# A change to a kernel

A Trainium2 kernel in raw Bass. Each change is traced through the code before it is run; then its result is given, and at the end why.

## The inputs

From the reference program:

~~~python
D_MODEL = 1024
BATCH = 1
SEQ = 1024
DEPTH = 1
GRID_W = 64
CTX_LEN = 256
HEAD_DIM = 64
A_HEADS = 8
A_KV_HEADS = 2
A_WINDOW = 128
A_BLOCK = 128
B_HEADS = 8
NA_MAX_KH = 8
NA_KW = 16
NA_ROW_BLOCK = 2
A_WIDTH = A_HEADS * HEAD_DIM
A_KV_WIDTH = A_KV_HEADS * HEAD_DIM
B_WIDTH = B_HEADS * HEAD_DIM
MIX_WIDTH = A_WIDTH + B_WIDTH
IN_COLS = A_WIDTH + 2 * A_KV_WIDTH + 3 * B_WIDTH
FFN_HIDDEN = -(-8 * D_MODEL // (3 * 256)) * 256
N_MOD = 6
ROPE_BASE = 10000.0
EPS = 1e-6
CHUNK = 64
N_MIXERS = 4
GLA_HEADS = 4
GLA_DK = (D_MODEL // 2) // GLA_HEADS
GLA_DV = D_MODEL // GLA_HEADS
GLA_GATE_RANK = 16
GLA_TAU = 16.0
GLA_IN = 2 * GLA_HEADS * GLA_DK + 2 * GLA_HEADS * GLA_DV + GLA_GATE_RANK
POOL_WINDOWS = (2, 4, 8, 16)
POOL_GROUPS = len(POOL_WINDOWS)
POOL_GW = D_MODEL // POOL_GROUPS
SSD_DINNER = 2 * D_MODEL
SSD_HEADDIM = 64
SSD_HEADS = SSD_DINNER // SSD_HEADDIM
SSD_GROUPS = 4
SSD_HPG = SSD_HEADS // SSD_GROUPS
SSD_STATE = 128
SSD_CONV = 4
SB_HEADS = 16
def setup_inputs(seed=0):
    out = dict(first_inputs(seed))
    for name, value in second_inputs(seed + 1).items():
        if name != "x":
            out[name + "_2"] = value
    return out
def setup_inputs(seed=0):
    import zlib
    import numpy as np
    out = dict(_drawn_inputs(seed))
    spreads = {}
    factors = {'norm1_g': 3.813,
     'qn_a': 8.0,
     'kn_a': 8.0,
     'sink_a': 8.0,
     'qn_b': 8.0,
     'kn_b': 8.0,
     'rpb_b': 8.0,
     'on_a': 3.027,
     'on_b': 3.03,
     'ffn_norm_w_2': 4.519,
     'final_norm_w_2': 2.851,
     'gla_norm_w_2': 5.305,
     'ffn_conv_b_2': 4.504}
    for name, (base, spread) in spreads.items():
        noise = np.random.default_rng([zlib.crc32(name.encode()), seed]).standard_normal(out[name].shape)
        drawn = base * np.exp(spread * noise) if base else spread * noise
        out[name] = __import__('jax').numpy.asarray(drawn.astype(out[name].dtype))
    for name, factor in factors.items():
        out[name] = (out[name] * factor).astype(out[name].dtype)
    return out
~~~

## The kernel

This version passes the check below. Parts that the changes do not touch are left out, as marked.

~~~python
from contextlib import ExitStack
import numpy as np
import concourse.bass as bass
from concourse import mybir
F = mybir.dt.float32
R = mybir.dt.float32r
BF = mybir.dt.bfloat16
ALU = mybir.AluOpType
ACT = mybir.ActivationFunctionType
AX = mybir.AxisListType.X
KB = 1024
BIG = 1.0e30
C_ID, C_ONE, C_BLK, C_PERM, C_SUF, C_DV, C_ML, C_MR = [128 * i for i in range(8)]
C_IND = 1024
C_EPS = 1026
C_N = 1032
# ... lines 17 to 22 left out
NPAIR, NSLAB, NHID = 22, 44, 22
# ... lines 24 to 30 left out
DNG = [4, 2, 4, 4, 4, 4]
# ... lines 32 to 51 left out
        self.sem, self.at, self.n = sem, {}, 0
    def mark(self, event):
        self.n += 1
        assert self.at.setdefault(event, self.n) == self.n, event
        return self.sem, 1
    def __call__(self, event):
        return self.sem, self.at[event]
class Landing:
    def __init__(self, sems, per=1):
        self.sems, self.per = sems, per
    def inc(self, n):
        return self.sems[n % len(self.sems)], 16
# ... lines 64 to 67 left out
        self.n, self.i, self.of, self.back, self.held = n, 0, {}, [[] for _ in range(n)], None
# ... lines 69 to 75 left out
        self.of[name], self.back[j] = j, list(back)
# ... lines 77 to 90 left out
def slab_of(kind, m=0):
    return PLAN.index((kind, m))
def slab_src(T, s):
    kind, m = PLAN[s]
# ... lines 95 to 101 left out
UNITS = [("k", 0, True)] + [("k", m, False) for m in range(4)] + [("q", m, True) for m in range(4)]
UNITS += [("v", m, False) for m in range(5)] + [("q", m, False) for m in range(4)]
NU = len(UNITS)
ROPED, VALUES = 8, 13
TURNS = [_u for _u in range(NU) if UNITS[_u][2]]
# ... lines 107 to 133 left out
def build(nc, T, out):
    o = 16512
    def at(name, off, shape, dt):
        return nc.alloc_sbuf_tensor_at(name, shape, dt, offset=off)
    cst = at("cst", o, [128, C_N], F); o += C_N * 4
# ... lines 139 to 153 left out
    A_RAW, A_W = o, o + 12 * KB
# ... lines 155 to 157 left out
    AH = o
# ... lines 159 to 162 left out
    wb_at = [A_W, A_W + 4 * KB, A_W + 8 * KB, A_W + 12 * KB, V + 44 * KB, V + 48 * KB]
# ... lines 164 to 178 left out
    ID = cst[:, C_ID:C_ID + 128]
    EPS = cst[:, C_EPS:C_EPS + 1]
    ONE = cst[:, C_ONE:C_ONE + 128]
    P_QB, P_KA, P_KB, P_V = U, U + 16 * KB, U + 21 * KB, U + 41 * KB
    P_QA, P_CS = U + 66 * KB, U + 82 * KB
    P_SQ, P_RS, P_RP = U + 90 * KB, U + 95 * KB, U + 100 * KB
# ... lines 185 to 194 left out
    qa = at("qa", P_QA, [128, 4, 1024], F)
    cs = at("cs", P_CS, [128, 2, 1024], F)
    sq = at("sq", P_SQ, [128, 1280], F)
    rs = at("rs", P_RS, [128, 1280], F)
# ... lines 199 to 204 stand in the diff
    pt = at("pt", AH + 11 * KB, [128, 2, 2, 7, 128], R)
    qs = [at(f"qs{z}", a, [128, 1024], R) for z, a in enumerate([A_W, AH + 25 * KB])]
    qx = at("qx", A_W + 8 * KB, [128, 1024], R)
    kh = [at(f"kh{z}", a, [128, 1280], R) for z, a in enumerate([A_RAW, AH + 29 * KB])]
    kl = [at(f"kl{z}", a, [128, 1280], R) for z, a in enumerate([A_RAW + 5 * KB, AH + 41 * KB])]
    osq = at("osq", AH + 62 * KB, [128, 512], F)
    ii = at("ii", AH + 39 * KB, [128, 64], F)
# ... lines 212 to 249 left out
    with ExitStack() as ctx:
        S = [ctx.enter_context(nc.psum_tensor(f"S{i}", [128, 1024], F)) for i in range(3)]
# ... lines 252 to 261 left out
        l_x, l_raw, l_mod, l_mr, l_bias = (landing("l_" + n, k) for n, k in
                                           (("x", 8), ("raw", 3), ("mod", 4), ("mr", 3), ("bias", 2)))
# ... lines 264 to 268 left out
        made, summed, turned = signal("made"), signal("summed"), signal("turned")
        mod_made, l_turn = signal("mod_made"), landing("l_turn", 1, 8)
        scored, weighed, joined, swung = signal("scored"), signal("weighed"), signal("joined"), signal("swung")
        gated, held_g, kv_made, o_made = signal("gated"), signal("held_g"), signal("kv_made"), signal("o_made")
        a_set, a_sq, a_ln, a_rs, a_aff = (signal("a_" + n) for n in ("set", "sq", "ln", "rs", "aff"))
# ... lines 274 to 278 left out
        d_nrm, d_rp, d_set, d_ot, d_nm, d_pl = (signal("d_" + n) for n in ("nrm", "rp", "set", "ot", "nm", "pl"))
# ... lines 280 to 286 left out
        SL, ML, BANK = Slots(3), Slots(2), {}
# ... lines 288 to 325 left out
        def row_free(f, s):
            if f == "f2":
                return a_ub(("f2", s))
            return a_act(("f1", s)) if s < 2 else d_mul(("f1", 1, s - 2))
# ... lines 330 to 336 stand in the diff
                return (qa if rope else qb)[:, m, :], 1024
            return (ka[:, :] if rope else kb[:, m, :]), 1280
        def tensor_program(e):
            def step(w, name, kt, mm, k, j, hi, lo, jc=None, cx=None, each=None, parts=(0, 1, 2)):
                for n in parts:
# ... lines 342 to 344 left out
                    first, last = k == 0 and n == 0, k == kt - 1 and n == 2
                    lhs = wt[:, w % 2, k, 0:mm]
                    e.matmul(S[j][0:mm, 0:512], lhs, x[:, k, 0:512], start=first, stop=last)
                    i = e.matmul(S[j][0:mm, 512:1024], lhs, x[:, k, 512:1024], start=first, stop=last)
                    if cx is not None:
                        i = e.matmul(M[jc][0:mm, 0:256], lhs, cx[n // 2][:, k, :], start=first, stop=last)
# ... lines 351 to 380 left out
            def gemm_pair(names, ws, ready, ready_lo, backs, backs_c=(None, None), cx=None, mms=(128, 128), fill=(), both=4, warm=0):
# ... lines 382 to 390 left out
                def run_hi(a, k):
                    e.wait_ge(*ready(k))
                    if cx is not None:
                        e.wait_ge(*a_hh(("inc", k)))
# ... lines 395 to 397 left out
                def run_lo(a, k):
                    e.wait_ge(*ready_lo(k))
                    if cx is not None:
                        e.wait_ge(*d_hl(("inc", k)))
# ... lines 402 to 422 left out
            j = SL.take(e, "ms", (a_ln, "ms"))
            jc = ML.take(e, "ms", (a_ln, "ms"))
# ... lines 425 to 434 left out
            for k in range(8):
# ... lines 436 to 439 left out
                e.matmul(M[jc][:, 0:256], ONE, xq[:, a, 1024:1280], start=k == 0, stop=k == 7).then_inc(*summed.mark(("ms", k)))
# ... lines 441 to 447 left out
            def unit_sums(u, j=None):
# ... lines 449 to 471 left out
                i.then_inc(*summed.mark(u))
# ... lines 473 to 476 left out
            for s in range(2, NU):
# ... lines 478 to 481 left out
                if s == NU - 1:
# ... lines 483 to 486 left out
            last_sum = SL.take(e, ("sum", NU - 1), (a_ln, NU - 1))
# ... lines 488 to 504 left out
            def join(i):
                s = i % 2
                e.wait_ge(*d_ot(i))
                if i == 0:
                    e.wait_ge(*d_set("ii"))
                e.matmul(S[s][:, 960:1024], ot[:, i % 2, :], ii[:, :], start=True, stop=True).then_inc(*joined.mark(i))
# ... lines 511 to 543 left out
            def turn_weights(i):
# ... lines 545 to 547 left out
                for half in range(2):
# ... lines 549 to 552 left out
                    for x in tiles:
                        i_ = e.transpose(bank[k][:, 128 * (x - 4 * half):128 * (x - 4 * half) + 128],
                                         pp[:, i % 3, 128 * x:128 * x + 128], ID)
# ... lines 556 to 566 left out
                    e.wait_ge(*p_v(n))
                for x, v in enumerate([8, 9] + [k0 // 128 + x for x in range(nt - 2)]):
                    i_ = e.matmul(M[i % 2][:, 0:256], vh[:, n % 2, v, :], pt[:, i % 2, :, x, :], start=x == 0, stop=x == nt - 1)
                i_.then_inc(*weighed.mark(i))
# ... lines 571 to 577 stand in the diff
                    if i < NI + 2:
                        e.wait_ge(*a_exp(i - 2))
                    e.wait_ge(*a_out(i - 6))
                    if i >= NI + 2:
# ... lines 582 to 604 left out
            def sum_squares(tag):
                a = 0 if tag == "out" else 1
                j = SL.take(e, tag, (a_ln, (tag, 1)))
# ... lines 608 to 610 left out
                for c, r in enumerate(HALF):
                    e.wait_ge(*a_sq((tag, 7, c)))
                    e.matmul(S[j][:, r], ONE, sqt[:, a, r], start=False, stop=True).then_inc(*summed.mark((tag, c)))
# ... lines 614 to 667 left out
            def ffn(f, dn):
# ... lines 669 to 691 left out
                def down(g, m, j, k, halves=(0, 1)):
# ... lines 693 to 699 left out
                    for n_, (wt, x) in enumerate(((hi, fh[a % 8]), (lo, fh[a % 8]), (hi, fl[a % 8]))):
                        if n_ == 2 and m == 0:
                            e.wait_ge(*p_fl((dn, a)))
                        first, last = k == 0 and n_ == 0, k == DNG[g] - 1 and n_ == 2
# ... lines 704 to 794 left out
            def head_sums(h):
                j = SL.take(e, ("hs", h), (a_ln, ("hs", h)))
                e.wait_ge(*p_gsq(h))
                e.matmul(S[j][:, 0:512], cst[:, C_DV:C_DV + 128], gsq[:, 0, 0:512], start=True, stop=True)
                e.matmul(S[j][:, 512:1024], cst[:, C_DV:C_DV + 128], gsq[:, 0, 512:1024], start=True, stop=True).then_inc(*summed.mark(("hs", h)))
# ... lines 800 to 827 left out
        def scalar_program(e):
            def split_hi(w):
# ... lines 830 to 839 left out
                e.activation(flat(wh[:, w % 2, :, :])[:, 0:n], raw[:, w % 3, 0:n], ACT.Copy).then_inc(*w_hi.mark(w))
            e.wait_ge(*l_const(0))
            e.activation(csl[:, :], csl[:, :], ACT.Silu).then_inc(*a_set.mark("csl"))
            e.activation(idb[:, :], ID, ACT.Copy)
            e.activation(mlb[:, :], cst[:, C_ML:C_ML + 128], ACT.Copy)
            e.activation(mrb[:, :], cst[:, C_MR:C_MR + 128], ACT.Copy).then_inc(*a_set.mark("masks"))
            for k in range(8):
# ... lines 847 to 850 left out
                if k >= 3:
                    e.wait_ge(*summed(("ms", k - 3)))
                e.activation(xq[:, k % 3, :], xw[:, k, :], ACT.Square).then_inc(*a_sq.mark(("ms", k)))
            j, jc = SL.of["ms"], ML.of["ms"]
            e.wait_ge(*summed(("ms", 7)))
            e.activation(rs[:, 0:1024], S[j][:, :], ACT.Ln, bias=EPS)
            e.activation(rs[:, 1024:1280], M[jc][:, 0:256], ACT.Ln, bias=EPS).then_inc(*a_ln.mark("ms"))
            e.wait_ge(*a_ln("ms"))
            e.activation(rs[:, :], rs[:, :], ACT.Exp, scale=-0.5).then_inc(*a_rs.mark("ms"))
            split_hi(0)
            split_hi(1)
            for k in range(8):
                xk = xw[:, k, :]
                e.wait_ge(*d_xr(k))
                e.activation(xk[:, 0:1024], xk[:, 0:1024], ACT.Identity, bias=mv[:, M_MOD + k:M_MOD + k + 1]).then_inc(*a_aff.mark(k))
                e.activation(xk[:, 1024:1280], xk[:, 1024:1280], ACT.Identity,
                             bias=mv[:, M_CMOD + k:M_CMOD + k + 1]).then_inc(*a_aff.mark(("c", k)))
                e.wait_ge(*a_aff(k))
                e.activation(hh[:, k, :], xk[:, 0:1024], ACT.Copy).then_inc(*a_hh.mark(("in", k)))
                e.wait_ge(*a_aff(("c", k)))
                e.activation(hch[:, k, :], xk[:, 1024:1280], ACT.Copy).then_inc(*a_hh.mark(("inc", k)))
            def unit_norm(u):
                kind, m, rope = UNITS[u]
                j = SL.of["sum", u]
                if kind == "v":
                    jc, c = ML.of["sum", u], 128 * m
                    e.wait_ge(*turned(u))
                    if m == 0:
                        e.wait_ge(*d_mr(31))
                    e.activation(vv[:, 0:8, c:c + 128], S[j][:, :].rearrange("p (a b) -> p a b", b=128), ACT.Copy)
                    e.activation(vv[:, 8:10, c:c + 128], M[jc][:, 0:256].rearrange("p (a b) -> p a b", b=128), ACT.Copy).then_inc(*a_vv.mark(u))
                    return
                dst, w = unit_tile(u)
                e.wait_ge(*d_ev(u))
                if u > 0:
                    if UNITS[u - 1][0] != "v":
                        e.wait_ge(*summed(u - 1))
# ... lines 888 to 893 stand in the diff
                if u == VALUES + 1:
                    e.wait_ge(*p_rope(ROPED))
                rs = unit_rs(u)
                i = e.activation(rs[:, 0:1024], S[j][:, :], ACT.Ln, bias=EPS)
                i.then_inc(*a_ln.mark(u))
                last = u
# ... lines 900 to 909 stand in the diff
            unit_norm(0)
            split_hi(3)
            e.wait_ge(*l_cb(0))
            e.activation(cb[:, :], cb[:, :], ACT.Silu).then_inc(*a_set.mark("cb"))
            for s in range(2, NU):
                if s == NU - 1:
                    e.wait_ge(*made(NU - 2))
                    e.wait_ge(*p_rope(ROPED))
                    e.activation(qs[0][0:64, :], qa[0:64, 0, :], ACT.Copy).then_inc(*a_k.mark(("q", 0)))
                    e.activation(kh[0][0:64, :], ka[0:64, :], ACT.Copy).then_inc(*a_k.mark(("k", 0)))
                unit_norm(s - 1)
                if s + 2 < NU:
                    split_hi(s + 2)
                if s == VALUES:
                    e.wait_ge(*a_vv(VALUES - 1))
                    e.wait_ge(*p_rope(ROPED))
                    for n in range(2):
                        e.activation(vh[:, n, :, 0:64], vv[:, :, 64 * n:64 * n + 64], ACT.Copy).then_inc(*a_k.mark(("v", n)))
            e.wait_ge(*l_sink(0))
            e.activation(snk[:, 8:16], snk[:, 0:8], ACT.Copy, scale=-1.0).then_inc(*a_set.mark("sink"))
            unit_norm(NU - 1)
            def out_square(n, b, got):
# ... lines 932 to 936 left out
                else:
                    e.wait_ge(*d_set("ii"))
                e.activation(osq[:, :], (oa, ob)[n][:, b, :], ACT.Square, accum_out=oss[:, c:c + 1]).then_inc(*a_osq.mark(("sq", c)))
            def out_ln(n):
                o8 = slice(8 * n, 8 * n + 8)
                e.wait_ge(*a_osq(("sq", 8 * n + 7)))
                e.activation(ors[:, o8], oss[:, o8], ACT.Ln, bias=EPS, scale=1.0 / 512).then_inc(*a_osq.mark(("ln", n)))
            def out_exp(n):
                o8 = slice(8 * n, 8 * n + 8)
                e.wait_ge(*a_osq(("ln", n)))
                e.activation(ors[:, o8], ors[:, o8], ACT.Exp, scale=-0.5).then_inc(*a_osq.mark(("r", n)))
            for i in range(NI + 4):
                if i < NI:
                    n, kind, h, p, b, k0, L = ITEMS[i]
                    if kind == "b" and b == 0:
                        e.wait_ge(*l_bias(h))
                        e.activation(bt[h % 2][:, :], bt[h % 2][:, :], ACT.Copy, scale=-1.0).then_inc(*a_bt.mark(h))
                if i >= 4:
                    n, kind, h, p, b, k0, L = ITEMS[i - 4]
                    if kind == "a" and b % 4 == 3:
                        c = 8 * (n % 4) + b - 3
                        e.wait_ge(*a_exp(i - 4))
                        e.activation(dsn[:, c:c + 4], nmx[:, c:c + 4], ACT.Exp, bias=snk[:, h:h + 1]).then_inc(*a_sink.mark((n, b // 4)))
                if 1 <= i <= NI:
                    k0, L = ITEMS[i - 1][5:]
                    nt = (256 + L + 127) // 128
                    for half in range(1 + LAST_HALF[i - 1]):
# ... lines 964 to 969 left out
                        e.activation(flat(pt[:, (i - 1) % 2, 0, 4 * half:4 * half + x, :]), src, ACT.Copy).then_inc(*a_pt.mark((i - 1, half)))
                if i < NI:
                    n, kind, h, p, b, k0, L = ITEMS[i]
                    c, w = b + 8 * (n % 4), 256 + L
                    e.wait_ge(*d_nm(i))
                    if i >= 3:
# ... lines 976 to 995 stand in the diff
                        out_square(1, b, (15, 0) if b == 0 else None)
                if i == NI + 2:
                    split_hi(FIRST["out"] + 1)
                    e.preload_act_table_set("natural_log")
            w0 = FIRST["out"]
            def turn_out(k):
                g = vec[:, V_ONA + k:V_ONA + k + 1]
                for half in range(2):
                    e.wait_ge(*turned(("out", k, half)))
                    e.activation(hh[:, k, HALF[half]], turned_out(k, half), ACT.Copy, scale=g).then_inc(*a_hh.mark(("out", k, half)))
# ... lines 1006 to 1019 left out
            def rstd(tag, dst):
                j = SL.of[tag]
                for c, r in enumerate(HALF):
                    e.wait_ge(*summed((tag, c)))
                    e.activation(dst[:, r], S[j][:, r], ACT.Ln, bias=EPS).then_inc(*a_ln.mark((tag, c)))
                for c, r in enumerate(HALF):
                    e.wait_ge(*a_ln((tag, c)))
                    e.activation(dst[:, r], dst[:, r], ACT.Exp, scale=-0.5).then_inc(*a_rs.mark((tag, c)))
            def normed(tag):
                rstd(tag, rs2)
                for c, r in enumerate(HALF):
                    e.wait_ge(*d_y((tag, 0, c)))
                    e.activation(hh[:, 0, r], tt_[:, TT[tag, 0], r], ACT.Copy).then_inc(*a_hh.mark((tag, 0) if c else (tag, 0, 0)))
                for k in range(1, 8):
                    e.wait_ge(*d_y((tag, k)))
                    e.activation(hh[:, k, :], tt_[:, TT[tag, k], :], ACT.Copy).then_inc(*a_hh.mark((tag, k)))
# ... lines 1036 to 1046 left out
            def block_hi(f, w0, n):
# ... lines 1048 to 1055 left out
                e.activation(flat(wbh[wslot(f, n)][:, :, :])[:, 0:x.shape[1]], x, ACT.Copy).then_inc(*w_hi.mark((f, n)))
# ... lines 1057 to 1066 left out
            def part_hi(f, part, j):
# ... lines 1068 to 1072 left out
                e.activation(th[part][:, j, :], src, ACT.Copy).then_inc(*a_th.mark((f, part, j)))
            def keep(f, t):
# ... lines 1075 to 1079 left out
                e.activation(cp1[:, q % 2, :], quarter(q, p), ACT.Copy).then_inc(*a_cp.mark((f, q)))
# ... lines 1081 to 1084 left out
            def tap(q, s):
# ... lines 1086 to 1092 left out
                e.activation(buf[:, s, :], ub[:, 2 * (q % 2) + s, 2:1026], ACT.Identity, scale=vec[:, V_CW + 88 + n:V_CW + 89 + n],
                             bias=vec[:, V_CB + n:V_CB + n + 1]).then_inc(*a_tap.mark(("f2", q, s)))
# ... lines 1095 to 1257 left out
            for m in range(4):
# ... lines 1259 to 1262 left out
                e.activation(gq[:, m, :], S[SL.of[w]][:, :], ACT.Copy, scale=float(128 ** -0.5)).then_inc(*a_q.mark(m))
            def form(k):
# ... lines 1265 to 1267 left out
                e.activation(hh[:, k, :], vo_part(k), ACT.Copy).then_inc(*a_hh.mark(("go", k)))
            for m in range(8):
# ... lines 1270 to 1278 left out
                e.activation(gt2[:, m % 2, :], S[SL.of[w]][:, :], ACT.Silu).then_inc(*a_gate.mark(m))
# ... lines 1280 to 1287 left out
        def vector_program(e):
# ... lines 1289 to 1291 left out
            last = None
            for n in range(16 - NPM):
# ... lines 1294 to 1296 left out
                for i in range(2):
                    c = (M_RAW, M_CMOD)[i] + NPM + n
                    if last is not None:
                        e.wait_ge(*d_mod(last))
                    last = (n, i)
                    e.tensor_tensor_reduce(mjk[:, :], mtl[:, n, :], crow[:, i, :], 1.0, 0.0, ALU.mult, ALU.add,
                                           mv[:, c:c + 1]).then_inc(*d_mod.mark(last))
            mp = M[ML.of["mod"]][:, 0:2 * NPM].rearrange("p (m c) -> p c m", c=2)
            e.wait_ge(*d_mod(last))
            e.tensor_tensor(mv[:, M_MOD + NPM:M_MOD + 16], mv[:, M_RAW + NPM:M_RAW + 16], vec[:, V_BMOD + NPM:V_BMOD + 16], ALU.add)
            e.tensor_tensor(mv[:, M_CMOD + NPM:M_CMOD + 16], mv[:, M_CMOD + NPM:M_CMOD + 16], vec[:, V_BMOD + NPM:V_BMOD + 16], ALU.add)
            e.wait_ge(*mod_made(NPM - 1))
            e.tensor_tensor(mv[:, M_MOD:M_MOD + NPM], mp[:, 0, :], vec[:, V_BMOD:V_BMOD + NPM], ALU.add)
            e.tensor_tensor(mv[:, M_CMOD:M_CMOD + NPM], mp[:, 1, :], vec[:, V_BMOD:V_BMOD + NPM], ALU.add).then_inc(*d_mv.mark("cmod"))
            e.wait_ge(*d_mv("cmod"))
            e.scalar_tensor_tensor(mv[:, M_G1:M_G1 + 8], mv[:, M_MOD + 8:M_MOD + 16], 1.0, vec[:, V_N1:V_N1 + 8],
                                   ALU.add, ALU.mult).then_inc(*d_mv.mark("g1"))
            e.wait_ge(*d_mv("g1"))
            e.scalar_tensor_tensor(mv[:, M_GC:M_GC + 8], mv[:, M_CMOD + 8:M_CMOD + 16], 1.0, vec[:, V_N1:V_N1 + 8],
                                   ALU.add, ALU.mult).then_inc(*d_mv.mark("gc"))
            e.wait_ge(*d_mv("gc"))
            e.wait_ge(*a_rs("ms"))
            def scaled(k):
                xk = xw[:, k, :]
                e.scalar_tensor_tensor(xk[:, 0:1024], xk[:, 0:1024], mv[:, M_G1 + k:M_G1 + k + 1], rs[:, 0:1024], ALU.mult, ALU.mult)
                e.scalar_tensor_tensor(xk[:, 1024:1280], xk[:, 1024:1280], mv[:, M_GC + k:M_GC + k + 1], rs[:, 1024:1280],
                                       ALU.mult, ALU.mult).then_inc(*d_xr.mark(k))
            scaled(0)
            for k in range(8):
# ... lines 1326 to 1330 left out
                e.wait_ge(*a_hh(("inc", k)))
                e.tensor_tensor(hcl[:, k, :], xk[:, 1024:1280], hch[:, k, :].bitcast(F), ALU.subtract).then_inc(*d_hl.mark(("inc", k)))
            def unit_take(u):
                kind, m, rope = UNITS[u]
                e.wait_ge(*made(u))
                if kind == "v":
                    d = (vt if m % 2 else sq)[:, :]
                    if m == 0:
                        e.wait_ge(*summed(u - 1))
                    elif m == 1:
                        e.wait_ge(*d_nrm(u - 2))
                    else:
                        e.wait_ge(*turned(u - 2))
                else:
                    d = unit_tile(u)[0]
                if kind != "q":
                    e.tensor_copy(d[:, 1024:1280], M[ML.of[u]][:, 0:256]).then_inc(*d_ev.mark(("c", u)))
                e.tensor_copy(d[:, 0:1024], S[SL.of[u]][:, :]).then_inc(*d_ev.mark(u))
            def unit_norm(u):
                kind, m, rope = UNITS[u]
                if kind == "v":
                    return
                dst, w = unit_tile(u)
                if kind == "k":
                    g = vec[:, V_KA:V_KA + 1] if rope else vec[:, V_KB:V_KB + 1]
                else:
                    g = mv[:, M_QA:M_QA + 1] if rope else mv[:, M_QB:M_QB + 1]
                e.wait_ge(*a_rs(u))
                e.wait_ge(*d_ev(u))
                e.scalar_tensor_tensor(dst[:, 0:w], dst[:, 0:w], g, unit_rs(u)[:, 0:w], ALU.mult, ALU.mult).then_inc(*d_nrm.mark(u))
            def unit_rope(u):
                if not UNITS[u][2]:
                    return
                e.wait_ge(*l_turn(TURNS.index(u)))
                if u == 0:
                    e.wait_ge(*l_cs(0))
                x = rp[TURNS.index(u) % 2]
                e.tensor_tensor(x[:, :], x[:, :], cs[:, 1, :], ALU.mult).then_inc(*d_rp.mark(u))
            def mod_rows(s):
                for n in range(4 * s - 4, 4 * s):
# ... lines 1371 to 1376 left out
                    e.tensor_tensor_reduce(r, r, cb[:, :], 1.0, 0.0, ALU.mult, ALU.add, mv[:, c:c + 1]).then_inc(*d_mr.mark(n))
            unit_take(0)
            unit_take(1)
            unit_norm(0)
            mod_rows(1)
# ... lines 1382 to 1399 stand in the diff
                                ALU.add).then_inc(*d_mv.mark("mod"))
                e.wait_ge(*d_mv("mod"))
                e.scalar_tensor_tensor(mv[:, M_G2:M_G2 + 8], mv[:, M_MOD + 32:M_MOD + 40], 1.0, vec[:, V_N2:V_N2 + 8],
                                       ALU.add, ALU.mult).then_inc(*d_mv.mark("g2"))
            def take_out(i):
                n, kind, h, p, b, k0, L = ITEMS[i]
                if b % 4 == 3:
                    c, half = 8 * (n % 4) + b - 3, b // 4
                    if kind == "a":
                        e.wait_ge(*a_sink((n, half)))
                        e.tensor_tensor(den[:, c:c + 4], den[:, c:c + 4], dsn[:, c:c + 4], ALU.add).then_inc(*d_rdn.mark(("d", n, half)))
# ... lines 1411 to 1416 left out
            for i in range(NI + 4):
                if i >= 4:
                    take_out(i - 4)
                if i < NI:
# ... lines 1421 to 1432 left out
                    else:
                        e.tensor_reduce(nm, D[:, 0:256], AX, ALU.min).then_inc(*d_nm.mark(("r", i)))
                        e.wait_ge(*d_nm(("r", i)))
                        if b == 0:
# ... lines 1437 to 1446 stand in the diff
                    for half in range(1 + LAST_HALF[i - 1]):
                        x = min(4, nt - 4 * half)
                        k = BANK[i - 1, half]
                        src = S[2][:, 512 * k:512 * k + 128 * x]
# ... lines 1451 to 1453 left out
                if 2 <= i < NI + 2:
# ... lines 1455 to 1457 left out
                    e.tensor_reduce(ot[:, i % 2, :], M[i % 2][:, 0:256].rearrange("p (a b) -> p b a", b=128), AX, ALU.add).then_inc(*d_ot.mark(i - 2))
# ... lines 1459 to 1464 left out
            def weight_sums(f, q, parts):
                a, b = rf[2 * q % 4], rf[(2 * q + 1) % 4]
                a11, a12, a21, a22 = a[:, 0:512], a[:, 512:1024], b[:, 0:512], b[:, 512:1024]
                for p in parts:
                    if p == 5:
# ... lines 1470 to 1473 left out
                        i = e.tensor_tensor(s1t[:, q % 2, :], a21, a22, ALU.add)
# ... lines 1475 to 1486 left out
            def residual(m, w, res, gate, halves):
                j = SL.of[w]
                for c, r in enumerate(HALF if halves else (slice(0, 1024),)):
                    e.wait_ge(*made(("half", w) if halves and c == 0 else w))
                    x = xt[:, m, r]
                    if gate is not None:
                        i = e.scalar_tensor_tensor(x, S[j][:, r], gate, x, ALU.mult, ALU.add)
                    else:
                        i = e.tensor_tensor(x, S[j][:, r], x, ALU.add)
                    i.then_inc(*d_res.mark((res, c) if halves else res))
            def normed(tag, gain):
                def scaled(k):
                    if k == 0:
                        for c, r in enumerate(HALF):
                            e.wait_ge(*a_rs((tag, c)))
# ... lines 1502 to 1528 left out
            def part_sums(f, tag, gain, shifted):
                def scaled(k):
                    e.wait_ge(*l_keep(k + (8 if f == "f2" else 0)))
                    if k == 0:
                        for c, r in enumerate(HALF):
                            e.wait_ge(*a_rs((tag, c)))
# ... lines 1535 to 1548 left out
                for j in range(4):
# ... lines 1550 to 1553 left out
                    e.tensor_tensor(tf["t2"][:, j, :], tf["t3"][:, j, :], a0, ALU.add).then_inc(*d_t.mark((f, "t2", j)))
# ... lines 1555 to 1561 left out
            def quarter_sum(f, t):
# ... lines 1563 to 1567 left out
                if p == 2:
                    e.wait_ge(*a_cp((f, q)))
                    e.tensor_tensor(quarter_dst(f, q, 11), cp1[:, s, :], quarter(q, 2), ALU.add).then_inc(*d_c.mark((f, q, 11)))
# ... lines 1571 to 1630 left out
            def ffn(f, dn, tag, gain, gate):
# ... lines 1632 to 1671 left out
                for g, m in DOWN:
                    t = down_at(g, m)
                    last = g == len(DNG) - 1
# ... lines 1675 to 1686 left out
            e.memset(glr[:, :], 1.0).then_inc(*d_set.mark("glr"))
            e.wait_ge(*made(wl_))
            e.wait_ge(*d_set("glr"))
            e.tensor_copy(glr[0:16, :], S[SL.of[wl_]][0:16, :]).then_inc(*d_gt.mark(wl_))
            Z = S[SL.of["decay"]][:, 0:512]
            def turn_kv(w):
                kind, m = PLAN[w]
                if kind == "gk":
# ... lines 1695 to 1697 left out
                    e.tensor_tensor(d, S[SL.of["turn", w]][:, :].rearrange("p (a b) -> p a b", b=128), d, ALU.mult).then_inc(*d_kd.mark(m))
            for n in range(12):
# ... lines 1700 to 1709 left out
                e.tensor_copy(gt2[:, n % 2, :], S[SL.of[w]][:, :]).then_inc(*d_gt.mark(w))
                if n > 0:
                    turn_kv(w - 1)
            def state(h, c):
# ... lines 1714 to 1719 left out
                else:
# ... lines 1721 to 1723 left out
                    i = e.scalar_tensor_tensor(gst[:, n % 8, :], gst[:, (n - 1) % 8, :], ege[:, h, c:c + 1], M[n % 2][:, 0:256],
                                               ALU.mult, ALU.add)
                i.then_inc(*d_st.mark(n))
            def head_norm(h):
                e.wait_ge(*a_rs(("hs", h)))
# ... lines 1729 to 1757 left out
            for c, r in enumerate(HALF):
                e.wait_ge(*a_rs(("out", c)))
# ... lines 1760 to 1763 left out
        def gpsimd_program(e):
# ... lines 1765 to 1773 left out
            def unit_rope(u):
# ... lines 1775 to 1777 left out
                x = unit_tile(u)[0][:, 0:1024]
                e.wait_ge(*l_turn(TURNS.index(u)))
# ... lines 1780 to 1784 left out
                e.tensor_tensor(x, x, rp[TURNS.index(u) % 2][:, :], ALU.add).then_inc(*p_rope.mark(u))
            split_lo(2)
            split_lo(3)
            for s in range(2, NU):
                if s >= 3:
                    unit_rope(s - 3)
                if s + 2 < NU:
                    split_lo(s + 2)
                if s == VALUES + 1:
# ... lines 1794 to 1797 left out
            def head_in(n):
# ... lines 1799 to 1801 left out
                if n == 1:
                    e.wait_ge(*made(NU - 1))
                    e.wait_ge(*p_rope(ROPED))
                else:
                    e.wait_ge(*scored(8 * (n - 2) + 7))
                    i = 8 * (n - 1) - 1
# ... lines 1808 to 1815 stand in the diff
                e.tensor_tensor(qx[own, :], src[own, :], qs[z][own, :].bitcast(F), ALU.subtract).then_inc(*p_k.mark(("ql", n) if with_k else n))
                if with_k:
                    k = kb[:, p - 4, :] if kind == "b" else ka[:, :]
                    e.tensor_copy(kh[z][own, :], k[own, :]).then_inc(*p_k.mark(("kh", n)))
                    e.wait_ge(*p_k(("kh", n)))
                    e.tensor_tensor(kl[z][own, :], k[own, :], kh[z][own, :].bitcast(F), ALU.subtract).then_inc(*p_k.mark(n))
                e.wait_ge(*p_k(n))
            def value_in(n):
# ... lines 1824 to 1826 left out
                if n == 8:
                    e.wait_ge(*a_vv(VALUES))
# ... lines 1829 to 1860 left out
            def square(tag, k):
# ... lines 1862 to 1867 left out
                else:
                    e.wait_ge(*p_x2((tag, k - 1)))
                    e.tensor_tensor(x2[:, :], x2[:, :], sqt[:, a, :], ALU.add).then_inc(*p_x2.mark((tag, k)))
# ... lines 1871 to 1938 left out
            def read_out():
                h, c = lag.pop(0)
                if c == 15:
                    e.wait_ge(*a_gsq(h))
                    e.tensor_tensor(gsq[:, 0, :], gsq[:, 0, :], gsq[:, 1, :], ALU.add).then_inc(*p_gsq.mark(h))
# ... lines 1944 to 1967 left out
        def sync_program(e):
            def load_slab(s, freed=None):
# ... lines 1970 to 1972 left out
                e.dma_start(raw[:, s % 3, 0:n], src).then_inc(*l_raw.inc(s))
            def load_mod(n):
                landed, i = mod_landing(n)
                e.dma_start(mtl[:, n, :], T["w_modT"][n]).then_inc(*landed.inc(i))
            def load_block(m):
                e.dma_start(mpe[:, m, :], T["w_mod0"][m]).then_inc(*l_hl.inc(m))
            e.dma_start(cst[:, :], T["cst"]).then_inc(*l_const.inc(0))
            e.dma_start(vec[:, :], T["vec"]).then_inc(*l_const.inc(0))
            e.dma_start(csl[:, :], T["cc"]).then_inc(*l_const.inc(0))
            e.dma_start(crow[:, 0, :], T["c_row"].to_broadcast([128, 1024])).then_inc(*l_crow.inc(0))
            e.dma_start(crow[:, 1, :], T["cx_row"].to_broadcast([128, 1024])).then_inc(*l_crow.inc(0))
# ... lines 1984 to 1986 left out
            for k in range(8):
                e.dma_start(xw[:, k, :], T["xT"][k]).then_inc(*l_x.inc(k))
# ... lines 1989 to 1999 left out
            e.dma_start(cs[:, :, :], T["cs"]).then_inc(*l_cs.inc(0))
            def load_mr(n):
                if n >= 3:
                    e.wait_ge(*d_mr(n - 3))
                e.dma_start(mr[:, n % 3, :], T["w_modT"][16 - NPM + n]).then_inc(*l_mr.inc(n))
            def turn_unit(u):
                k = TURNS.index(u)
                x = ka[:, 0:1024] if UNITS[u][0] == "k" else qa[:, UNITS[u][1], :]
# ... lines 2008 to 2026 stand in the diff
                own, other = slice(64 * z, 64 * z + 64), slice(64 - 64 * z, 128 - 64 * z)
                if n < 1:
                    e.wait_ge(*d_k(("q", n)))
                else:
# ... lines 2031 to 2038 left out
            e.wait_ge(*made(NU - 1))
            head_in(1)
            for h in range(2):
                e.dma_start(bt[h][:, :], T["bias"][h]).then_inc(*l_bias.inc(h))
            for i in range(NI):
                n, kind, h, p, b, k0, L = ITEMS[i]
                if b == 7 and kind == "b" and h + 2 < 8:
                    e.wait_ge(*d_nm(i))
                    e.dma_start(bt[h % 2][:, :], T["bias"][h + 2]).then_inc(*l_bias.inc(h + 2))
# ... lines 2048 to 2060 left out
            for k in range(8):
                e.dma_start(xt[:, k, :], T["xT"][k][:, 0:1024]).then_inc(*l_xt.inc(k))
            def load_rf(f, r):
# ... lines 2064 to 2066 left out
                e.dma_start(rf[r % 4][:, 0:n], src).then_inc(*l_rf.inc(load_index(f, r)))
            def keep_x(f, res, k):
                e.wait_ge(*d_res(res_event((res, k), k)))
                e.dma_start(T["keep" + f[1]][k], xt[:, k, :]).then_inc(*l_keep.inc(k + (8 if f == "f2" else 0)))
            def store_hidden(f, q, parts=(0, 1)):
                for s in parts:
# ... lines 2073 to 2077 left out
                    e.dma_start(T["hid" + f[1]][a], (pr if f == "f1" else tv)[:, s, :]).then_inc(*l_hid.inc(a + (NHID if f == "f2" else 0)))
            def load_hidden(f, a):
# ... lines 2080 to 2082 left out
                e.dma_start(ff[a % 8][:, :], T["hid" + f[1]][a]).then_inc(*l_hl.inc(hidden_index(f, a)))
            def load_x(f, k):
                last = NPAIR - 1
                if f == "f1":
# ... lines 2087 to 2089 left out
                    elif k < 6:
                        e.wait_ge(*d_mul((f, last, 21)))
                    else:
                        e.wait_ge(*l_hid(NHID - 2 + k - 6))
                elif k < 4:
                    e.wait_ge(*d_tap((f, last - 1 + k // 2, k % 2, 1)))
                elif k < 6:
                    e.wait_ge(*d_mul((f, last, k - 4)))
                    e.wait_ge(*d_tap((f, last, 1, 1)))
                else:
                    e.wait_ge(*l_hid(2 * NHID - 2 + k - 6))
                    e.wait_ge(*d_mul((f, last, 1)))
                e.wait_ge(*l_keep(k + (8 if f == "f2" else 0)))
                e.dma_start(xt[:, k, :], T["keep" + f[1]][k]).then_inc(*l_xt.inc(k + (8 if f == "f1" else 24)))
# ... lines 2104 to 2115 left out
            def ffn(f):
                last = NPAIR - 1
# ... lines 2118 to 2126 left out
                for a in range(8):
                    if a in (0, 2, 6):
                        e.wait_ge(*made((f, AT[last, {0: 2, 2: 6, 6: 7}[a]])))
# ... lines 2130 to 2184 left out
        SL, ML, BANK = Slots(3), Slots(2), {}
# ... lines 2186 to 2248 left out
def layout(i):
    f = np.float32
    A = {}
    cst, cs = constants()
# ... lines 2253 to 2316 left out
~~~

## The check

Each version is built for the chip and then run in the instruction-level simulator with its race detector on. The run must end, and the outputs must be finite and agree with the reference within bounds. A version can fail by a data race, a semaphore race, a deadlock, NaN or inf, wrong values, a read of memory that it has not written, or a refusal by the build. The simulator fills memory that was never written with NaN and refuses most reads of bytes that still belong to an earlier tile.

## Change 1, to the kernel above

~~~diff
--- before.py
+++ after.py
@@ -199,6 +199,7 @@
     rp = [at(f"rp{z}", P_RP + 4 * KB * z, [128, 1024], F) for z in range(2)]
     vt = at("vt", P_RS, [128, 1280], F)
     rsq = at("rsq", P_CS, [128, 1024], F)
+    rsl = at("rsl", A_W + 4 * KB, [128, 1024], F)
     xw = at("xw", P_V, [128, 8, 1280], F)
     xq = at("xq", P_KA, [128, 3, 1280], F)
     pp = at("pp", AH, [128, 3, 896], F)
@@ -330,7 +331,7 @@
         def turned_out(k, half):
             return S[SL.of["turn"]][:, HALF[half]] if k == 0 else M[ML.of["turn", k, half]][:, :]
         def unit_rs(u):
-            return rsq if u > VALUES else rs
+            return rsl if u == NU - 1 else rsq if u > VALUES else rs
         def unit_tile(u):
             kind, m, rope = UNITS[u]
             if kind == "q":
@@ -571,7 +572,7 @@
             for i in range(NI + 4):
                 if i < NI:
                     scores(i)
-                    if i == 0:
+                    if i == 1:
                         unit_sums(NU - 1, last_sum)
                         e.wait_ge(*d_set("pad"))
                 else:
@@ -888,6 +889,8 @@
                     else:
                         e.wait_ge(*turned(u - 1))
                 e.activation(sq[:, 0:w], dst[:, 0:w], ACT.Square).then_inc(*a_sq.mark(u))
+                if u == NU - 1:
+                    return
                 e.wait_ge(*summed(u))
                 if u > 0:
                     e.wait_ge(*d_nrm(max(v for v in range(u) if UNITS[v][0] != "v")))
@@ -900,10 +903,6 @@
                 if kind == "k":
                     last = ("c", u)
                     e.activation(rs[:, 1024:1280], M[ML.of["sum", u]][:, 0:256], ACT.Ln, bias=EPS).then_inc(*a_ln.mark(last))
-                if u < NU - 1:
-                    unit_exp(u, last)
-            def unit_exp(u, last):
-                w, rs = unit_tile(u)[1], unit_rs(u)
                 e.wait_ge(*a_ln(last))
                 e.activation(rs[:, 0:w], rs[:, 0:w], ACT.Exp, scale=-0.5).then_inc(*a_rs.mark(u))
             split_hi(2)
@@ -976,20 +975,25 @@
                         e.wait_ge(*turned((i - 3, LAST_HALF[i - 3])))
                     e.activation(pp[:, i % 3, 0:w], S[i % 2][:, 0:w], ACT.Exp, bias=nmx[:, c:c + 1], scale=-1.0,
                                  accum_out=den[:, c:c + 1]).then_inc(*a_exp.mark(i))
-                    if i == 1:
-                        unit_exp(NU - 1, NU - 1)
+                    if i == 0:
+                        e.wait_ge(*summed(NU - 1))
+                        e.activation(rsl[:, :], S[SL.of["sum", NU - 1]][:, :], ACT.Copy).then_inc(*a_ln.mark(NU - 1))
                 if i >= 4:
                     n, kind, h, p, b, k0, L = ITEMS[i - 4]
                     e.wait_ge(*joined(i - 4))
                     if i == 4:
-                        e.wait_ge(*d_nrm(NU - 1))
+                        e.wait_ge(*d_nrm(NU - 2))
                     e.activation((oa if kind == "a" else ob)[:, b, 64 * h:64 * h + 64], S[i % 2][:, 960:1024],
                                  ACT.Copy).then_inc(*a_out.mark(i - 4))
                 if 68 <= i < 76:
                     out_square(0, i - 68, (7, 1) if i == 68 else None)
                 if i == 76:
                     out_ln(0)
+                    e.wait_ge(*a_ln(NU - 1))
+                    e.activation(rsl[:, :], rsl[:, :], ACT.Ln, bias=EPS).then_inc(*a_ln.mark("last"))
                     out_exp(0)
+                    e.wait_ge(*a_ln("last"))
+                    e.activation(rsl[:, :], rsl[:, :], ACT.Exp, scale=-0.5).then_inc(*a_rs.mark(NU - 1))
                 if i == NI:
                     split_hi(FIRST["out"])
                     for b in range(4):
@@ -1382,18 +1386,18 @@
             for s in range(2, NU):
                 if s >= 3:
                     unit_rope(s - 3)
-                unit_norm(s - 1)
+                if s < NU - 1:
+                    unit_norm(s - 1)
                 if s == NU - 1:
                     e.wait_ge(*a_k(("q", 0)))
                     e.tensor_tensor(qx[0:64, :], qa[0:64, 0, :], qs[0][0:64, :].bitcast(F), ALU.subtract).then_inc(*d_k.mark(("q", 0)))
                     e.wait_ge(*a_k(("k", 0)))
                     e.wait_ge(*w_lo(NU - 1))
                     e.tensor_tensor(kl[0][0:64, :], ka[0:64, :], kh[0][0:64, :].bitcast(F), ALU.subtract).then_inc(*d_k.mark(0))
+                    unit_norm(s - 1)
                 unit_take(s)
                 if s <= 8:
                     mod_rows(s)
-            e.memset(pp[:, :, 832:896], 0.0).then_inc(*d_set.mark("pad"))
-            e.tensor_tensor(ii[:, :], cst[:, C_ID:C_ID + 64], cst[:, C_ID + 64:C_ID + 128], ALU.add).then_inc(*d_set.mark("ii"))
             def mod_rest():
                 e.wait_ge(*d_mr(31))
                 e.tensor_tensor(mv[:, M_MOD + 16:M_MOD + 48], mv[:, M_RAW + 16:M_RAW + 48], vec[:, V_BMOD + 16:V_BMOD + 48],
@@ -1437,10 +1441,14 @@
                             e.wait_ge(*a_bt(h))
                         e.tensor_tensor_reduce(D[:, 256:w], D[:, 256:w], bt[h % 2][:, B_COL[b]:B_COL[b] + L], 1.0, nm,
                                                ALU.add, ALU.min, nm).then_inc(*d_nm.mark(i))
-                    if i == 2:
-                        unit_norm(NU - 1)
+                    if i == 0:
+                        e.memset(pp[:, :, 832:896], 0.0).then_inc(*d_set.mark("pad"))
+                    if i == 1:
+                        e.tensor_tensor(ii[:, :], cst[:, C_ID:C_ID + 64], cst[:, C_ID + 64:C_ID + 128], ALU.add).then_inc(*d_set.mark("ii"))
                     if i == 8:
                         mod_rest()
+                    if i == 80:
+                        unit_norm(NU - 1)
                 if 1 <= i <= NI:
                     k0, L = ITEMS[i - 1][5:]
                     nt = (256 + L + 127) // 128
@@ -1808,8 +1816,8 @@
                     e.wait_ge(*p_out((ITEMS[i - 4][0], ITEMS[i - 4][4] // 4)))
                     if 79 <= i < 111:
                         e.wait_ge(*p_osc((0, (i - 79) // 4)))
-                if kind == "b" and n == 8:
-                    e.wait_ge(*d_nrm(NU - 1))
+                if kind == "b" and n in (8, 14):
+                    e.wait_ge(*d_nrm(NU - 2 if n == 8 else NU - 1))
                 with_k = kind == "b" or n == 1
                 e.tensor_copy(qs[z][own, :], src[own, :]).then_inc(*p_k.mark(("qh", n)))
                 e.wait_ge(*p_k(("qh", n)))
@@ -2008,19 +2016,20 @@
                 e.wait_ge(*d_nrm(u))
                 if k > 1:
                     e.wait_ge(*p_rope(TURNS[k - 2]))
+                rows, turned_rows = x, rp[k % 2]
                 for b in range(8):
-                    e.dma_start(rp[k % 2][16 * b:16 * b + 16, :], x[16 * (b ^ 1):16 * (b ^ 1) + 16, :]).then_inc(*l_turn.inc(0))
+                    e.dma_start(turned_rows[16 * b:16 * b + 16, :], rows[16 * (b ^ 1):16 * (b ^ 1) + 16, :]).then_inc(*l_turn.inc(0))
             n = 0
             for s in range(3, FIRST["out"]):
                 if s == 5:
                     e.wait_ge(*d_hl(("inc", 7)))
                     e.dma_start(cb[:, :], T["c_row"].to_broadcast([128, 1024])).then_inc(*l_cb.inc(0))
                 load_slab(s, w_lo(s - 3))
-                if s - 6 in TURNS:
-                    turn_unit(s - 6)
                 while n < min(32, 3 + 4 * (s - 5)):
                     load_mr(n)
                     n += 1
+                if s - 6 in TURNS:
+                    turn_unit(s - 6)
             e.dma_start(snk[:, 0:8], T["sink"].to_broadcast([128, 8])).then_inc(*l_sink.inc(0))
             def head_in(n):
                 kind, z = HEADS[n][0], n % 2
~~~

### Trace

1. The hunks, in diff order.
   - `rsl`: new 4 KiB tile at `A_W + 4 * KB`, fp32.
   - `unit_rs`: unit 17 (NU = 1+4+4+5+4 = 18) now uses `rsl`.
   - Tensor: `unit_sums(17)` and the `pad` wait move from i = 0 to i = 1.
   - Scalar `unit_norm(17)`: returns after its Square; `unit_exp` is folded back for the other units.
   - Scalar items: at i = 0 a Copy of the sum to `rsl`; at i = 76 Ln and Exp; at i = 4 the wait becomes `d_nrm(16)`.
   - Vector: `unit_norm(16)` follows the first head's splits; `pad` moves to i = 0, `ii` to i = 1, `unit_norm(17)` to i = 80.
   - GpSimd `head_in`: n = 8 waits `d_nrm(16)`, n = 14 waits `d_nrm(17)`.
   - Sync: local aliases in `turn_unit`; `load_mr` goes before `turn_unit`.

2. Bytes of `rsl`. It covers A_W+4 to A_W+8 KiB. `qs[0]` covers A_W to A_W+4, and `qx` covers A_W+8 to A_W+12. Weight slots go by `w % 2` in 4 KiB pieces, so this looks like slot 1 of a split weight, which slab 17 uses. Can the Copy overwrite slab 17 while matmuls read it? The Copy follows `e.wait_ge(*summed(NU - 1))`, which the tensor queue signals after unit 17's matmuls. The Trainium skill's TensorE page states that MATMULs start and complete in program order, so those reads are over. At the other end, `split_hi(FIRST["out"] + 1)` runs on scalar at i = NI+2, after `d_nm(81)` was seen; vector issues that after the read of `rsl` at i = 80. A low split of that slab needs the high half first. Other tiles among the omitted allocations cannot be checked.

3. Chain for unit 17. Scalar signals `a_sq(17)` before the item loop. At i = 0 it waits `d_nm(0)`, writes exp 0 and waits `summed(17)`. Tensor reaches that at i = 1 after `scores(1)`. Does `scores(1)` need anything scalar does after exp 0? It writes S[1], score slots go by `i % 2`, and the printed score-reuse waits name older items such as `a_out(i - 6)`. Tensor then waits `pad`, which vector marks at i = 0 after `d_nm(0)`. Vector reaches this without scalar's Copy. No cycle shows.

4. PSUM slot of the sum. `last_sum` is taken with release `(a_ln, NU - 1)`, and the Copy marks exactly that event, so users waiting on it now wait for the Copy. The old Ln on this slot came before exp 0, and the Copy comes after it. Does weight turning into S[2] rely on `a_exp(0)` alone? The waits of `turn_weights` for its first item are among omitted lines, and so is the slot arithmetic. The printed release event carries the right name; the rest stays an open risk. `scores(1)` now precedes the sum, so the slot must not be S[1]. The old order wrote the sum just before `scores(1)`, which fits the third slot.

5. Late Ln and Exp. At i = 76 scalar waits `a_ln(17)`, runs Ln in place, marks `a_ln("last")`, waits for it and runs Exp with `a_rs(17)`. Each in-place step is separated by a wait. The Copy holds the same fp32 sum that Ln read before, so values match. Vector at i = 80 waits `a_rs(17)`; scalar at 76 needs `d_nm(76)` and `joined(72)`, which needs the `ot` sum from vector at i = 74. Nothing at 76 needs vector 80.

6. Readers of unit 17's tile. Unit 17 is `("q", 3, False)`, that is `qb[:, 3, :]`. Heads 8 to 15 are kind b with `kb[:, p - 4, :]`, so pair 7 (n = 14 and 15) reads block 3. `head_in(14)` waits `d_nrm(17)`, and n = 15 follows on GpSimd. Heads 8 to 13 read blocks 0 to 2, units 14 to 16, covered by `d_nrm(16)` at n = 8. Head 14 follows `scored(103)` by its formula 8*(14-2)+7, while vector passes 80 earlier. Do scores of items 81 to 103 need head 14? They belong to heads before 14, so no loop forms.

7. The i = 4 wait. `oa` evidently covers some of the norm scratch (`cs`/`rsq`, `sq`, `rs`). `rsq` is last read by `unit_norm(16)`, hence `d_nrm(16)`. `sq` holding unit 17's squares is read by the sum, and scalar saw `summed(17)` at i = 0. `rsl` lies elsewhere. The weakened wait still covers each printed reader.

8. `pad` and `ii`. The memset writes columns 832 to 895 of all three `pp` slots while scalar may already write exp 0. Do they overlap? Item 0 is kind a; a 128 window over 128 blocks gives at most L = 384, so w is at most 640. Kind b with the 64-column pad ends at 832. The ranges are disjoint. `pp` lies over old activations, and `d_nm(0)` follows `scored(0)`, after all gemms. The transposes at tensor i = 1 and later follow the `pad` wait. `ii` is written at i = 1, and `join(0)` waits `d_set("ii")`. The `d_set` order pad, then ii is kept.

9. Vector at s = 17. The splits wait `a_k(("q", 0))` and `a_k(("k", 0))`, which scalar issues at its s = 17 before `unit_norm(16)`. Scalar's `unit_norm(16)` waits `d_nrm(15)`, done at vector s = 16. `w_lo(17)` comes from GpSimd at its s = 15. `d_nrm` is still marked in ascending unit order.

10. Sync order. At s = 6, loads 3 to 6 wait `d_mr(0)` to `d_mr(3)`, produced by `mod_rows(1)`, which precedes `unit_rope(0)`. At s in general the last wait is `d_mr(4s-21)`, the end of `mod_rows(s-5)`; that vector trip needs at most `unit_rope(s-8)`, whose turn was issued at sync s-2. At s = 11 this is `d_mr(23)` in `mod_rows(6)`, needing rope 3, which is no turn. At s = 13 the cap of 32 stops at `d_mr(28)` in `mod_rows(8)`, whose trip ropes unit 5, turned at s = 11. The turn of unit 8 at s = 14 follows. No cycle; turns are only later than before. The aliases change no address.

11. Weighing. The riskiest access is the Copy out of the sum's PSUM slot after exp 0, against the first weight transpose; `(a_ln, NU - 1)` is the event that should close it, and its waiter is unprinted. A data race there is the leading failure. Every printed wait holds, and the moved waits at heads 8 and 14 match the units, so a pass is the likelier forecast.

Verdict before the run: it passes the check (chance of passing: 68 in 100).

### Result

The version failed with a semaphore race.

~~~text
SemaphoreRace: SP (I-25798) increments semaphore 166:l_turn0 from 384 to 400 and is not ordered after Pool (I-24230)'s wait for it >= 384, which can be met by SP (I-25784) (incremented it to 272), SP (I-25785) (incremented it to 288), SP (I-25786) (incremented it to 304), SP (I-25787) (incremented it to 320), SP (I-25788) (incremented it to 336), SP (I-25789) (incremented it to 352), SP (I-25790) (incremented it to 368), SP (I-25791) (incremented it to 384) and also by SP (I-25785) (incremented it to 288), SP (I-25786) (incremented it to 304), SP (I-25787) (incremented it to 320), SP (I-25788) (incremented it to 336), SP (I-25789) (incremented it to 352), SP (I-25790) (incremented it to 368), SP (I-25791) (incremented it to 384) and this update: on hardware the wait may pass after either.
~~~

## Why change 1 failed

Another version passed the same check. Against the failing version:

~~~diff
--- before.py
+++ after.py
@@ -2014,6 +2014,8 @@
                 k = TURNS.index(u)
                 x = ka[:, 0:1024] if UNITS[u][0] == "k" else qa[:, UNITS[u][1], :]
                 e.wait_ge(*d_nrm(u))
+                if k > 0:
+                    e.wait_ge(*l_turn(k - 1))
                 if k > 1:
                     e.wait_ge(*p_rope(TURNS[k - 2]))
                 rows, turned_rows = x, rp[k % 2]
~~~

`l_turn = landing("l_turn", 1, 8)` is one semaphore. Turn k adds 8 × 16, so turn 2 (unit 6) should end at 384. SP's I-25784 to I-25791 are turn 2, and I-25798 is the first DMA of turn 3 (unit 7). Turn 3 waits `d_nrm(7)` and `p_rope(TURNS[1])`, that is unit 5, and nothing about turn 2. Its +16 can therefore replace I-25784's in Pool's wait for 384.

The kernel before the change has the same waits in its turns. One difference there: at s = 12 the turn preceded `load_mr(27)` on the same queue. `mod_rows(7)` uses row 27 before vector marks `d_nrm(7)`, so turn 3 came after row 27 had landed. Turn 2's DMAs and row 27 run on all 16 engines, and by the DMA page an engine's semaphore increment lands only after its earlier writes, so that landing shows that turn 2 had landed, which likely kept the old order clean in the check. After the swap rows 27 to 30 precede turn 2. Of the rows, only row 31 follows it before turn 3, and its wait is `d_mr(28)`, on a row loaded before turn 2.

The repair's `e.wait_ge(*l_turn(k - 1))` holds turn 3 until 384 is complete, a cure. A chip could be harmed: the Trainium skill's DMA page says two in-flight DMAs sharing a semaphore can pass a wait with stale data, here `rp` (not run). It also says completion is not FIFO per issuing engine, so queue order alone is no guarantee.

The trace in hindsight. Step 10 went wrong. It read the moved `load_mr` loop only for deadlock and concluded "No cycle; turns are only later than before." It never counted `l_turn`, and assumed that a later turn is a safer one. Printed were `l_turn.inc(0)` on every DMA, the single semaphore, and the wait on `TURNS[k - 2]`, which lets two turns be in flight. Listing the SP queue between turns 2 and 3 would have shown slab 13 and row 31 alone, against slab 13 and rows 27 to 30 before; the DMA page's warning about one semaphore for two DMAs in flight then applies.

Its `d_mr` arithmetic recounts correctly. Step 11 ranked the PSUM copy of step 4 as the leading risk; the version that passed has that code unchanged, so the check does not object to it. Step 1 did list the swap, but step 11 left it out of the weighing. Its "Every printed wait holds" was false: the printed `e.wait_ge(*l_turn(TURNS.index(u)))` on GpSimd is the wait that the message names.

To carry over. When loads are reordered on a queue whose DMAs share one counting semaphore, check for each batch what proves, before the next is issued, that the previous batch fully landed or that the wait which counts it has passed; a later load's full count on the same queue proves it only on the SDMA engines that the later load used.
